# A change to a kernel

A Trainium2 kernel in Tile. Each change is traced through the code before it is run; then its result is given, and at the end why.

## The inputs

From the reference program:

~~~python
D_MODEL = 1024
BATCH = 1
SEQ = 512
DEPTH = 2
GRID_W = 64
CTX_LEN = 256
MIX_WIDTH = D_MODEL
RET_WIDTH = MIX_WIDTH // 2
POOL_WIDTH = MIX_WIDTH - RET_WIDTH
RET_HEADS = 4
RET_HEAD_DIM = RET_WIDTH // RET_HEADS
RET_CHUNK = 128
POOL_WINDOWS = (2, 4, 8, 16)
POOL_GROUPS = len(POOL_WINDOWS)
POOL_GROUP_DIM = POOL_WIDTH // POOL_GROUPS
IN_PROJ_WIDTH = 4 * RET_WIDTH + POOL_WIDTH
IN_PROJ_SPLITS = (RET_WIDTH, 2 * RET_WIDTH, 3 * RET_WIDTH, 4 * RET_WIDTH)
N_GROUPS = 4
EXPERTS_PER_GROUP = 8
N_EXPERTS = N_GROUPS * EXPERTS_PER_GROUP
TOP_K = 2
EXPERT_FF = D_MODEL // 2
MOE_BLOCK = 128
ROPE_BASE = 10000.0
NORM_EPS = 1e-6
kernel_name = "hybrid_retention_pool_hmoe_dit"
_drawn_inputs = setup_inputs
def setup_inputs(seed: int = 0) -> dict:
    key = jax.random.key(seed)
    ks = jax.random.split(key, 24)
    f32 = jnp.float32
    def nrm(k, shape, scale):
        return jax.random.normal(k, shape, f32) * scale
    gamma0 = 1.0 - 2.0 ** (-5.0 - np.arange(RET_HEADS, dtype=np.float32))
    logit0 = jnp.asarray(np.log(gamma0 / (1.0 - gamma0)), f32)
    return {
        "x": nrm(ks[0], (BATCH, SEQ, D_MODEL), 1.0),
        "c": nrm(ks[1], (BATCH, D_MODEL), 1.0),
        "ctx": nrm(ks[2], (BATCH, CTX_LEN, D_MODEL), 1.0),
        "c_ctx": nrm(ks[3], (D_MODEL,), 1.0),
        "ada_w": nrm(ks[4], (DEPTH, D_MODEL, 6 * D_MODEL), 0.5 * D_MODEL ** -0.5),
        "ada_b": nrm(ks[5], (DEPTH, 6 * D_MODEL), 0.02),
        "norm1_g": 1.0 + nrm(ks[6], (DEPTH, D_MODEL), 0.1),
        "w_in": nrm(ks[7], (DEPTH, D_MODEL, IN_PROJ_WIDTH), D_MODEL ** -0.5),
        "decay_fwd": logit0[None, :] + nrm(ks[8], (DEPTH, RET_HEADS), 0.05),
        "decay_bwd": logit0[None, :] + nrm(ks[9], (DEPTH, RET_HEADS), 0.05),
        "pool_w": nrm(ks[10], (DEPTH, POOL_GROUPS, POOL_GROUP_DIM, POOL_GROUP_DIM), POOL_GROUP_DIM ** -0.5),
        "pool_scale": 1.0 + nrm(ks[11], (DEPTH, POOL_WIDTH), 0.1),
        "w_out": nrm(ks[12], (DEPTH, MIX_WIDTH, D_MODEL), MIX_WIDTH ** -0.5),
        "norm2_g": 1.0 + nrm(ks[13], (DEPTH, D_MODEL), 0.1),
        "router_g_w": nrm(ks[14], (DEPTH, D_MODEL, N_GROUPS), D_MODEL ** -0.5),
        "router_g_b": nrm(ks[15], (DEPTH, N_GROUPS), 0.01),
        "router_e_w": nrm(ks[16], (DEPTH, D_MODEL, N_EXPERTS), D_MODEL ** -0.5),
        "router_e_b": nrm(ks[17], (DEPTH, N_EXPERTS), 0.01),
        "exp_w_gate": nrm(ks[18], (DEPTH, N_EXPERTS, D_MODEL, EXPERT_FF), D_MODEL ** -0.5),
        "exp_w_up": nrm(ks[19], (DEPTH, N_EXPERTS, D_MODEL, EXPERT_FF), D_MODEL ** -0.5),
        "exp_w_down": nrm(ks[20], (DEPTH, N_EXPERTS, EXPERT_FF, D_MODEL), EXPERT_FF ** -0.5),
        "final_norm_g": 1.0 + nrm(ks[21], (D_MODEL,), 0.1),
    }
def setup_inputs(seed=0):
    import zlib
    import numpy as np
    out = dict(_drawn_inputs(seed))
    spreads = {}
    factors = {'router_g_b': 32.017, 'router_e_b': 6.64}
    for name, (base, spread) in spreads.items():
        noise = np.random.default_rng([zlib.crc32(name.encode()), seed]).standard_normal(out[name].shape)
        drawn = base * np.exp(spread * noise) if base else spread * noise
        out[name] = __import__('jax').numpy.asarray(drawn.astype(out[name].dtype))
    for name, factor in factors.items():
        out[name] = (out[name] * factor).astype(out[name].dtype)
    return out
~~~

## The kernel

This version passes the check below. Parts that the changes do not touch are left out, as marked.

~~~python
import math
from contextlib import ExitStack
import concourse.bass as bass
import concourse.tile as tile
from concourse import mybir
from concourse._compat import with_exitstack
F32 = mybir.dt.float32
F16 = mybir.dt.float16
BF16 = mybir.dt.bfloat16
I32 = mybir.dt.int32
U32 = mybir.dt.uint32
AF = mybir.ActivationFunctionType
# ... lines 13 to 20 left out
KC = 8
NE = 32
FF = 512
CAP = 96
# ... lines 25 to 36 left out
def kernel_body(ctx: ExitStack, tc: tile.TileContext, a: dict, out: bass.AP):
    nc = tc.nc
    pc = ctx.enter_context(tc.tile_pool(name="const", bufs=1))
# ... lines 40 to 50 left out
    def W(shape, dt, name="wt"):
        return pw.tile(shape, dt, name=name, tag="W")
# ... lines 53 to 56 left out
    V, A, Q, T = nc.vector, nc.scalar, nc.gpsimd, nc.tensor
    modr = [pd.tile([6, 2, D], F32, name=f"modr{l}") for l in range(DEPTH)]
    xs = [pd.tile([6 * 128, D], F32, name=f"xs{l}") for l in range(DEPTH)]
    hs = [pd.tile([(6 - 2 * l) * 128, 2 * D], F16, name=f"hs{l}") for l in range(DEPTH)]
# ... lines 61 to 85 left out
    for n in ADA_PE:
        ada_plan[0][n].append(pk.pop(0))
    for n in ADA_DVE:
        ada_plan[0][n].append(mk.pop(0))
    assert not pk and not mk
    mk = [(1, s, q) for s in range(2, 6) for q in range(4)]
    ada_plan.append([[mod_item(*mk[n - 4])] if n > 3 else [] for n in range(20)])
    for l in range(DEPTH):
        if l:
            items += [win_item(l, g, hf) for g in (4, 0) for hf in range(2)]
        else:
            for n in (0, 1, "w0", 2, 3, "w1", 4, 5, 6, 7):
                items.append(win_item(0, 4, int(n[1])) if isinstance(n, str) else ada_item(0, 0, n))
        for n in range(20):
            mi, sub = divmod(n, 4)
            if sub < 2 and l <= mi < 4:
                items.append(win_item(l, MATS[mi + 1], sub))
            if mi == 4 and sub >= 2:
                items.append(wout_item(l, 0, sub - 2))
# ... lines 105 to 107 left out
        for e in range(1, NE):
            order += [(e + 1, 0), (e, 2), (e + 1, 1)] if e + 1 < NE else [(e, 2)]
# ... lines 110 to 119 left out
    def get(*key):
# ... lines 121 to 124 left out
        t = raws.pop(key)
# ... lines 126 to 139 left out
    for j in range(2):
        t = G([128, 2, D], F32, "x")
        nc.sync.dma_start(out=t, in_=x_src[j * 256:(j + 1) * 256, :].rearrange("(t p) d -> p t d", p=128))
        xt.append(t)
# ... lines 144 to 177 left out
    ones16 = pc.tile([128, 128], F16, name="ones16")
    V.memset(ones16, 1.0)
    tri16 = pc.tile([128, 128], F16, name="tri16")
    ident16 = pc.tile([128, 128], F16, name="ident16")
    zero16 = pc.tile([1, 128], F16, name="zero16")
# ... lines 183 to 194 left out
        V.tensor_tensor(u, u, dec, op=ALU.max)
        A.activation(u, u, AF.Exp, scale=-1.0)
        V.tensor_scalar(z, u, 2.0, None, op0=ALU.add)
        V.reciprocal(z, z)
        V.tensor_tensor(z, z, u, op=ALU.mult)
        V.tensor_tensor(z2, z, z, op=ALU.mult)
# ... lines 201 to 206 left out
        V.tensor_tensor(acc, acc, z, op=ALU.mult)
        V.tensor_scalar(lg, dec, 0.0, None, op0=ALU.min)
        V.scalar_tensor_tensor(lg, acc, -2.0, lg, op0=ALU.mult, op1=ALU.add)
        V.tensor_scalar(nlg, lg, -1.0, None, op0=ALU.mult)
        V.tensor_scalar(lg128, lg, 128.0, None, op0=ALU.mult)
# ... lines 212 to 218 left out
    def ada_chunk(l, s, c):
# ... lines 220 to 235 left out
        if s == 0:
            V.tensor_copy(bt, pt)
            ada_late.append((l, c // 2, bt))
            return
        nc.sync.dma_start(out=bt, in_=a["adab1"])
        V.tensor_tensor(bt, pt, bt, op=ALU.add)
# ... lines 242 to 253 left out
    def mod_chunk(l, sec, q):
# ... lines 255 to 275 left out
        if q == 3:
            mod_done.append((l, sec, nv))
    mod_done = []
    def mod_sums(keep=0):
        while len(mod_done) > keep:
            l, sec, nv = mod_done.pop(0)
            acc = accs.pop((l, sec))
# ... lines 283 to 295 left out
            bt, gt = adabg.pop((l, sec))
# ... lines 297 to 313 left out
    def ada_columns():
        while ada_late:
            l, q, bt = ada_late.pop(0)
# ... lines 317 to 340 left out
        V.scalar_tensor_tensor(lo, t, WS, hi, op0=ALU.mult, op1=ALU.subtract)
    convs = {}
    def conv_w(kind, l, g, hf):
        if hf == 0:
            convs[kind, l, g] = (G([128, KC, 512], F16, "whi"), G([128, KC, 512], F16, "wlo"))
# ... lines 346 to 355 left out
        (eng or V).tensor_tensor(lo, src, hi, op=ALU.subtract)
    SEGS = ((0, 0, 4), (1, 4, 2))
    def x_transpose(xtiles, v, chunks, dst):
        nt = SEGS[v][2]
# ... lines 360 to 366 left out
    def alloc_hT():
        return (G([128, KC, 512], F16, "hTh"), G([128, KC, 512], F16, "hTl"), G([128, 2, KC, 256], F16, "hTc"))
    mod_pend = []
    def mod_flush(keep=0):
        while len(mod_pend) > keep:
            lo, tmp, hi, eng = mod_pend.pop(0)
            eng.tensor_tensor(lo, tmp, hi, op=ALU.subtract)
    def modulate(l, hT, src, v, c, in_sbuf):
# ... lines 375 to 388 left out
        mod_pend.append((lo, tmp, hi, Q if c % 2 else V))
        mod_flush(2)
    def x_transpose_mod(l, xtiles, hT, v, chunks=range(KC)):
        nt = SEGS[v][2]
# ... lines 393 to 410 left out
        (eng or V).tensor_scalar(late[0], late[0], late[1], None, op0=ALU.mult)
    def proj_T(hT, wt, col, do_ctx=True, do_lat=True):
        hTh, hTl, hTc = hT
        hi, lo = wt
# ... lines 415 to 425 left out
    def pool_lat(hT, wt, pls, chunks, groups=range(4)):
        hi, lo = wt
# ... lines 428 to 431 left out
    def proj_v(hT, wt, vt):
        hTh, hTl, hTc = hT
        hi, lo = wt
        sl = slice(256, 384)
        for t0, nt in ((0, 4), (4, 2)):
# ... lines 437 to 471 left out
        V.tensor_tensor(dm, dm, ident, op=ALU.add)
# ... lines 473 to 477 left out
        for t0, nt in ((0, 4), (4, 2)):
# ... lines 479 to 501 left out
    def ret_scores(job):
# ... lines 503 to 505 left out
        for t0, nt in job["segs"]:
# ... lines 507 to 512 left out
            job["sw"].append(sw)
        for d, t0, nt in ((0, 0, 4), (1, 0, 4), (0, 5, 1), (1, 4, 1)):
# ... lines 515 to 519 left out
    def ret_o(job):
        vt, gt, rt1, sg_ = job["vt"], job["gt"], job["rt1"], job["st"]
        job["sq"], job["og"] = [], []
        for (t0, nt), sw in zip(job["segs"], job["sw"]):
# ... lines 524 to 540 left out
            job["sq"].append(sq)
            job["og"].append(og)
# ... lines 543 to 545 left out
        for (t0, nt), sq in zip(job["segs"], job["sq"]):
# ... lines 547 to 549 left out
        nt = sum(n for _, n in job["segs"])
# ... lines 551 to 556 left out
        for (t0, nt), og in zip(job["segs"], job["og"]):
# ... lines 558 to 564 left out
    def pool_front(l, g, pl, pcx):
        w = WINS[g]
        nt = 808 if pcx is not None else 528
# ... lines 568 to 571 left out
        if pcx is not None:
            streams.append((544, 256, pcx, 512))
# ... lines 574 to 607 left out
    def mixer(l, hT, ctx_out, pls):
        mix = (G([128, KC, 512], F16, "mixh"), G([128, KC, 512], F16, "mixl"),
               G([128, 2, KC, 256], F16, "mixc") if ctx_out else None)
# ... lines 611 to 623 left out
        wt = convs.pop(("win", l, 4))
        backs = []
        fronts = [lambda pcx, g=g: backs.append(pool_front(l, g, pls[g], pcx)) for g in range(4)]
        pcs = [None] * 4
        for g in range(4):
            if ctx_out:
                pcs[g] = proj_T(hT, wt, g, do_lat=False)[1]
            if g == 2:
                if ctx_out:
                    pool_mm(backs.pop(0), mix, pwt)
# ... lines 634 to 637 left out
        def pool_step(h, sub):
            if h == 0:
                if backs:
                    pool_mm(backs.pop(0), mix, pwt)
# ... lines 642 to 646 left out
        for h in range(H):
            wt = convs.pop(("win", l, h))
# ... lines 649 to 654 left out
            pl, pcx = proj_T(hT, wt, 1)
# ... lines 656 to 660 left out
            pl, pcx = proj_T(hT, wt, 0, do_ctx=ctx_out)
# ... lines 662 to 668 left out
            proj_v(hT, wt, vt)
# ... lines 670 to 673 left out
            pl, pcx = proj_T(hT, wt, 3, do_ctx=ctx_out)
# ... lines 675 to 683 left out
    def out_and_route(l, mix, job, nt):
        mh, ml, mc = mix
        nv = 2 if nt > 4 else 1
        wts = [convs.pop(("wout", l, 0))]
# ... lines 688 to 713 left out
        def resid(i, n, eng):
            v = 0 if i < 4 else 1
            pyt = pys.pop((i, n))[0]
# ... lines 717 to 720 left out
        def norm2(i, last):
# ... lines 722 to 724 left out
            if i % 2 == 0:
                h2.append(G([128, 2, 2, D], F16, f"h2_{i // 2}"))
            ht = h2[i // 2]
            for n in range(2):
# ... lines 729 to 732 left out
                if last and n == 0:
# ... lines 734 to 736 left out
                    lows.append(conv_hi(l, 1, 0, 0))
# ... lines 738 to 774 left out
        def rt_logits(i):
            V.scalar_tensor_tensor(rt.L[:, i, 0:36], prs.pop(i)[:, 0:36], ssx[i], rba[:, 0 if i < 4 else 1, :],
# ... lines 777 to 779 left out
        def router_load():
# ... lines 781 to 785 left out
            rcol.append(t)
# ... lines 787 to 802 left out
        def load_rows(v):
            if v == 0:
                rows.append(R([128, nv, D], F32, "modrow"))
# ... lines 806 to 808 left out
            rows.append(t)
# ... lines 810 to 825 left out
        wts.append(convs.pop(("wout", l, 1)))
# ... lines 827 to 831 left out
        for i in range(nt):
# ... lines 833 to 835 left out
            if i > 1 and lastt:
                rt_tr(i - 1, (0, 1))
                new_conv(l, 0, 2)
                lows.append(conv_hi(l, 0, 2, 0))
# ... lines 840 to 842 left out
            if lastt:
                conv_lo(lows.pop())
# ... lines 845 to 889 left out
        pe = W([128, nt, CAP], F16, "pe")
        rt.choose(i, [lambda j=j: make_sel(pe, rt.posm[:, :, 0:1], (j,), V) for j in range(i)])
# ... lines 892 to 894 left out
        make_sel(pe, rt.posm[:, :, 0:1], (i,), V)
# ... lines 896 to 898 left out
        conv_lo(lows.pop())
        return h2, rt, (pe, g0)
    class Route:
        def __init__(self, l, nt):
# ... lines 903 to 907 left out
            self.oh = W([128, nt, 32], F16, "roh")
            self.v4 = pc.tile([128, nt, 32, 4], F16, name=f"rv{l}", tag="rv")
            self.posm = pc.tile([128, nt, 32], F32, name=f"rp{l}", tag="rp")
# ... lines 911 to 915 left out
        def choose(self, i, between=()):
# ... lines 917 to 920 left out
            def gap():
                if between:
                    between.pop(0)()
# ... lines 924 to 939 left out
        def positions(self, i0, i1):
# ... lines 941 to 946 left out
            V.scalar_tensor_tensor(self.posm[:, i0:i1], pos, 1.0, oh[:, i0:i1], op0=ALU.add, op1=ALU.mult)
        def slots(self):
# ... lines 949 to 952 left out
            rs = W([128, 2, nt, 32], F16, "rtok")
            V.tensor_tensor(o2, oh, o1, op=ALU.subtract)
            self.ph = []
            for k, o in enumerate((o1, o2)):
                V.tensor_tensor(t1, self.posm, o, op=ALU.mult)
                V.tensor_reduce(ps[:, :, k], t1, axis=AX.X, op=ALU.add)
                V.tensor_tensor(rs[:, k], o, tv, op=ALU.mult)
                ph = W([128, nt, CAP], F16, "ph")
                make_sel(ph, ps[:, :, k:k + 1], range(nt), V)
                self.ph.append(ph)
# ... lines 963 to 978 left out
        def values(self):
# ... lines 980 to 995 left out
            for k, (o, w) in enumerate(((o1, w1), (o2, w2))):
                V.scalar_tensor_tensor(tv, o, VS, bc(w), op0=ALU.mult, op1=ALU.mult)
                rs.append(W([128, nt, 3, 32], F16, "rwt"))
# ... lines 999 to 1034 left out
    def make_sel(dst, posb, tiles, eng=None):
        for i in tiles:
            (eng or Q).tensor_scalar(dst[:, i, :], iot1, posb[:, i, :], None, op0=ALU.is_equal)
# ... lines 1038 to 1052 left out
    def gather_last(h2, pe, nt, pts):
        gather_mm(h2, pe, nt, (nt - 1,), pts)
        xh = W([128, KC, CAP], F16, "xh")
        xl = W([128, KC, CAP], F16, "xl")
# ... lines 1057 to 1064 left out
    def turn(xg):
        out = []
        for r in range(2):
            pt = pp.tile([128, KC, CAP], F16, name="pgx", tag="P")
# ... lines 1069 to 1071 left out
            out.append(pt)
        return out
    def turned(pts):
        xh = W([128, KC, CAP], F16, "xh")
        xl = W([128, KC, CAP], F16, "xl")
# ... lines 1077 to 1107 left out
    def act_split(sg):
        at = W([128, 2, 2, CAP], F16, "at")
# ... lines 1110 to 1116 left out
        for f in range(2):
            mm3(pt[0:CAP, :], at[:, 0, f, :], at[:, 1, f, :], hi[:, f, sl], lo[:, f, sl], f == 0, False)
        for f in range(2, 4):
            T.matmul(pt[0:CAP, :], lhsT=sg[:, f, :], rhs=raw[:, f - 2, sl], start=False, stop=(f == 3))
        return pt
    def down_out(pt, wcol, yt, n):
        A.activation(yt[0:CAP, n * 512:(n + 1) * 512], pt[0:CAP, :], AF.Copy, scale=wcol)
    def gate_rows(yg, ctx, g2r, nv):
        if nv == 1:
            return [g2r[0:CAP, 0, n * 512:(n + 1) * 512] for n in range(2)]
        gn = yg[0:CAP, 1, :]
        Q.tensor_scalar(gn, g2r[0:CAP, 1, :], ctx, None, op0=ALU.mult)
        Q.tensor_tensor(gn, gn, g2r[0:CAP, 0, :], op=ALU.add)
        return [gn[:, n * 512:(n + 1) * 512] for n in range(2)]
    def scatter(l, yg, si, gs, eng):
        yt = yg[:, 0, :]
        for n in range(2):
            yn = yt[0:CAP, n * 512:(n + 1) * 512]
            eng.tensor_tensor(yn, yn, gs[n], op=ALU.mult)
        scatter_rows(l, yg, si)
    def scatter_rows(l, yg, si):
        Q.indirect_dma_start(
            out=xs[l], out_offset=bass.IndirectOffsetOnAxis(ap=si, axis=0),
            in_=yg[0:si.shape[0], 0, :], in_offset=None, bounds_check=6 * 128 - 1, oob_is_err=False,
            compute_op=ALU.add)
    natives = {}
    def new_conv(l, e, m):
        if m == 2:
            t = G([128, 2, 2, 1024], F16, "wd")
            convs[l, e, m] = (t[:, 0], t[:, 1])
            return
        convs[l, e, m] = (G([128, KC, 512], F16, "whi"), G([128, KC, 512], F16, "wlo"))
    def conv_e(l, e, m, hf):
        if hf == 0:
            new_conv(l, e, m)
        hi, lo = convs[l, e, m]
        t = get("exp", l, e, m, hf)
        k_ = 4 if m < 2 else 2
        conv_half(t, hi[:, k_ * hf:k_ * hf + k_, :], lo[:, k_ * hf:k_ * hf + k_, :])
        pump()
    def conv_hi(l, e, m, hf):
        k_ = 4 if m < 2 else 2
        sl = slice(k_ * hf, k_ * hf + k_)
        hi, lo = convs[l, e, m]
        t = get("exp", l, e, m, hf)
        A.activation(hi[:, sl, :], t, AF.Copy, scale=WS)
        return lo[:, sl, :], t, hi[:, sl, :]
    def conv_lo(low):
        lo, t, hi = low
        V.scalar_tensor_tensor(lo, t, WS, hi, op0=ALU.mult, op1=ALU.subtract)
        pump()
    def moe(l, h2, rt, pe0, nt, post_load=None):
        nv = 2 if nt > 4 else 1
        posm, v4 = rt.posm, rt.v4
        def overflow_blocks():
            _, vals = nc.values_load_multi_w_load_instructions(
                rt.novi[0:1, 0:1], engines=mybir.ALL_ENGINES, min_val=0, max_val=16)
            nov = vals[0]
            bc = pc.tile([128, 6], F32, name=f"bc{l}")
            eix = pc.tile([1, 1], I32, name=f"eix{l}")
            V.memset(bc[:, 0:1], -1.0)
            with tc.If(nov > 0):
                with tc.For_i(0, nov) as _i:
                    V.tensor_scalar(bc[:, 0:1], bc[:, 0:1], 1.0, None, op0=ALU.add)
                    cmp, eq = rt.ov[:, 3], rt.ov[:, 4]
                    V.tensor_scalar(cmp, rt.cum, bc[:, 0:1], None, op0=ALU.is_le)
                    V.tensor_reduce(bc[:, 1:2], cmp, axis=AX.X, op=ALU.add)
                    V.tensor_tensor(cmp, cmp, rt.nb, op=ALU.mult)
                    V.tensor_reduce(bc[:, 2:3], cmp, axis=AX.X, op=ALU.add)
                    V.tensor_tensor(bc[:, 3:4], bc[:, 0:1], bc[:, 2:3], op=ALU.subtract)
                    V.tensor_scalar(bc[:, 3:4], bc[:, 3:4], 1.0, float(CAP), op0=ALU.add, op1=ALU.mult)
                    V.tensor_scalar(eq, iot32, bc[:, 1:2], None, op0=ALU.is_equal)
                    V.tensor_copy(eix, bc[0:1, 1:2])
                    _, ev = nc.values_load_multi_w_load_instructions(
                        eix[0:1, 0:1], engines=[ET.SP], min_val=0, max_val=NE - 1)
                    ev = ev[0]
                    eqb = eq.unsqueeze(1).to_broadcast([128, nt, 32])
                    wt = W([128, 512], F32, "pm2")
                    pm = wt[:, 0:nt * 32].rearrange("p (t e) -> p t e", e=32)
                    pb, vf = wt[:, 256:256 + nt].unsqueeze(2), wt[:, 264:264 + nt]
# ... lines 1197 to 1203 stand in the diff
                        V.tensor_copy(vb[:, :, q], vf)
                    pe = W([128, nt, CAP], F16, "pe")
                    make_sel(pe, pb, range(nt))
                    sv, si = slot_vals(pe, lambda i: vb[:, i, :], nt)
                    fetch(l, xg[:, 0], si[:, :1])
                    xe = turned(turn(xg[:, 0]))
                    rawb = R([128, 2048], F32, "raw")
                    wb = [G([128, 4096], F16, n) for n in ("whi", "wlo")]
                    def weights(m):
                        hi, lo = (w.rearrange("p (c n) -> p c n", c=KC if m < 2 else 4) for w in wb)
                        nm = ("exp_w_gate", "exp_w_up", "exp_w_down")[m]
                        rr, k_ = (512, 4) if m < 2 else (256, 2)
                        for hf in range(2):
                            raw = rawb.rearrange("p (c n) -> p c n", c=k_)
                            nc.sync.dma_start(out=raw, in_=a[nm][l, bass.ds(ev, 1), hf * rr:(hf + 1) * rr, :].rearrange(
                                "a (p c) f -> p (a c) f" if m < 2 else "a (c p) f -> p (a c) f", p=128))
                            conv_half(raw, hi[:, k_ * hf:k_ * hf + k_, :], lo[:, k_ * hf:k_ * hf + k_, :])
                        return hi, lo
                    pgt = P([128, 4, CAP], "pgate")
                    gate_up(weights(0), xe, pgt)
                    sg = act_gate(pgt)
                    put = P([128, 4, CAP], "pup")
                    gate_up(weights(1), xe, put)
                    act_mult(put, sg)
                    V.tensor_scalar(sg[:, 2:4], sg[:, 2:4], IWS, None, op0=ALU.mult)
                    at = W([128, 2, 4, CAP], F16, "atf")
                    split(at[:, 0], at[:, 1], sg)
                    hi, lo = weights(2)
                    yg = G([128, 2, D], F32, "ye")
                    gs = gate_rows(yg, sv[0:CAP, 3:4], g2r, nv)
                    for n in range(2):
                        pt = P([128, 512], "pdn")
                        sl = slice(n * 512, (n + 1) * 512)
                        for f in range(4):
# ... lines 1238 to 1244 stand in the diff
                eng.dma_start(out=xl[i // 2][:, i % 2, :], in_=xs[l][i * 128:(i + 1) * 128, :])
        def sel_transposed(pe):
            pt = P([128, 512], "pst")
            for i in range(4):
                T.matmul(pt[0:CAP, i * 128:(i + 1) * 128], lhsT=pe[:, i, :], rhs=ident16, start=True, stop=True)
            t = W([128, 512], F16, "selT")
            A.copy(t[0:CAP], pt[0:CAP])
            return t
        def last_down(w, raw, at, sg, yg, e, gs):
            yh = G([128, 2, D], F16, "yh")
            for n in range(2):
                sl = slice(n * 512, (n + 1) * 512)
                pt = down_mm(w, raw, at, sg, n)
                yn = yg[0:CAP, 0, sl]
                V.scalar_tensor_tensor(yn, pt[0:CAP, :], rt.sv[0:CAP, 0, e:e + 1], gs[n], op0=ALU.mult, op1=ALU.mult)
                A.activation(yh[0:CAP, 0, sl], yn, AF.Copy)
                (V if n else Q).tensor_tensor(yh[0:CAP, 1, sl], yn, yh[0:CAP, 0, sl], op=ALU.subtract)
            return yh
        def add_last(selT, yh):
            for i in range(4):
                for n in range(2):
                    sl = slice(n * 512, (n + 1) * 512)
                    pt = P([128, 512], "pcm")
                    for r in range(2):
                        T.matmul(pt, lhsT=selT[0:CAP, i * 128:(i + 1) * 128], rhs=yh[0:CAP, r, sl],
                                 start=(r == 0), stop=(r == 1))
                    xx = xl[i // 2][:, i % 2, sl]
                    V.tensor_tensor(xx, pt, xx, op=ALU.add)
        st["depth"] = NR
        lows = []
        def hi_(e, m, hf):
            if hf == 0:
                new_conv(l, e, m)
            lows.append(conv_hi(l, e, m, hf))
        def lo_():
            conv_lo(lows.pop(0))
        def native(e):
            natives[l, e] = get("exp", l, e, 2, 1)
        def weight(e):
            return rt.sv[0:CAP, 0, e:e + 1]
        def slot(e):
            return rt.si[:, e:e + 1]
        yes = [G([128, 2, D], F32, "ye") for _ in range(2)]
        for t in yes:
            Q.memset(t[CAP:128, 0], 0.0)
        def rows_of(e):
            yg = yes[e % 2]
            return yg, gate_rows(yg, rt.sv[0:CAP, 1, e:e + 1], g2r, nv)
        xg = G([128, 2, 2 * D], F16, "xg")
        Q.memset(xg.bitcast(F32), 0.0)
        pe, g0 = pe0
        xe = gather_last(h2, pe, nt, g0)
        pgt = P([128, 4, CAP], "pgate")
        gate_up(convs.pop((l, 0, 0)), xe, pgt)
        rt.slots()
        for e in (1, 2):
            fetch(l, xg[:, e % 2], slot(e))
        hi_(1, 0, 1)
        sg = act_gate(pgt)
        g2r = mod_rows(l, 3, nv, False)
        if nv == 2:
            Q.tensor_tensor(g2r[:, 1, :], g2r[:, 1, :], g2r[:, 0, :], op=ALU.subtract)
        put = P([128, 4, CAP], "pup")
        gate_up(convs.pop((l, 0, 1)), xe, put)
        lo_()
        hi_(1, 1, 0)
        xe = turned(turn(xg[:, 1]))
# ... lines 1312 to 1318 stand in the diff
            at = act_split(sg)
            if lows:
                lo_()
# ... lines 1322 to 1332 stand in the diff
                next(vals)
# ... lines 1334 to 1340 stand in the diff
            gate_up(convs.pop((l, e + 1, 0)), xe, pgt)
            if nx2:
                for hf in range(2):
                    hi_(e + 2, 0, hf)
                    lo_()
                    if e == 0:
                        next(vals)
            sg = act_gate(pgt)
            hi_(e + 1, 2, 0)
            native(e + 1)
            lo_()
            if nx2:
                pt = down_mm(w, raw, at, sgd, 0)
                down_out(pt, weight(e), yg[:, 0, :], 0)
                hi_(e + 2, 1, 0)
                pt = down_mm(w, raw, at, sgd, 1)
                down_out(pt, weight(e), yg[:, 0, :], 1)
                scatter(l, yg, slot(e), gs, Q)
                xn = turned(turn(xg[:, e % 2]))
                lo_()
                hi_(e + 2, 1, 1)
                if e == 0:
                    fetch(l, xg[:, 1], slot(3))
                if e + 4 < NE:
                    fetch(l, xg[:, e % 2], slot(e + 4))
            else:
                yh = last_down(w, raw, at, sgd, yg, e, gs)
                scatter_rows(l, yg, slot(e))
            put = P([128, 4, CAP], "pup")
            gate_up(convs.pop((l, e + 1, 1)), xe, put)
            xe = xn
# ... lines 1372 to 1378 stand in the diff
            conv_w("win", 1, 4, 1)
        yh = last_down(w, raw, at, sgd, yg, NE - 1, gs)
        if l == 0:
            scatter_rows(l, yg, slot(NE - 1))
        add_last(sels[1], yh)
        return xl
    iot1 = pc.tile([128, CAP], F16, name="iot1")
    st["depth"] = NR
    pump()
    dtabs = decay_tables()
    next(dtabs)
    norm_in_place(xt)
    V.tensor_scalar(iot1, iot[:, 0:CAP], 1.0, None, op0=ALU.add)
    V.tensor_scalar(tri16, dtab, 0.0, None, op0=ALU.is_gt)
    V.tensor_copy(ident16, ident)
    V.tensor_scalar(dpos, dtab, 0.0, None, op0=ALU.max)
    V.tensor_scalar(dneg, dtab, -1.0, 0.0, op0=ALU.mult, op1=ALU.max)
    xT = [G([128, 4, 512], F32, "xTl") for _ in range(2)]
    x_transpose(xt, 0, range(4), xT)
    hT = alloc_hT()
    def quarter(q):
        for c in (2 * q, 2 * q + 1):
            ada_chunk(0, 0, c)
    def columns(q):
        ada_columns()
        for c in (2 * q, 2 * q + 1):
            modulate(0, hT, xT[c // 4][:, c % 4, :], 0, c, True)
    next(dtabs, None)
    quarter(0)
    wt = convs["win", 0, 4] = (G([128, KC, 512], F16, "whi"), G([128, KC, 512], F16, "wlo"))
    raw = get("win", 0, 4, 0)
    A.activation(wt[0][:, 0:2, :], raw[:, 0:2, :], AF.Copy, scale=WS)
    columns(0)
    V.scalar_tensor_tensor(wt[1][:, 0:2, :], raw[:, 0:2, :], WS, wt[0][:, 0:2, :], op0=ALU.mult, op1=ALU.subtract)
    mod_flush()
    conv_half(raw[:, 2:4, :], wt[0][:, 2:4, :], wt[1][:, 2:4, :])
    pump()
    pls = [P([128, 512], "pjl") for _ in range(4)]
    xc = G([128, 2, D], F32, "x")
    nc.sync.dma_start(out=xc, in_=c_src.rearrange("(t p) d -> p t d", p=128))
    xTc = G([128, KC, 256], F32, "xTc")
    for q in range(1, 4):
        pool_lat(hT, wt, pls, (2 * q - 2,))
        if q < 3:
            x_transpose(xt, 0, (2 * q + 2, 2 * q + 3), xT)
        else:
            x_transpose([xc], 1, range(2), [xTc])
            x_transpose([xc], 1, range(2, 4), [xTc])
        quarter(q)
        if q == 3:
            x_transpose([xc], 1, range(4, 6), [xTc])
        if q == 2:
            st["depth"] = 5
        pool_lat(hT, wt, pls, (2 * q - 1,), (0, 1))
        columns(q)
        mod_flush()
        pool_lat(hT, wt, pls, (2 * q - 1,), (2, 3))
        if q == 1:
            conv_w("win", 0, 4, 1)
        if q == 2:
            norm_in_place([xc])
        if q == 3:
            x_transpose([xc], 1, range(6, KC), [xTc])
    nc.sync.dma_start(out=par, in_=a["par"])
    nc.sync.dma_start(out=cf[:, CF0:], in_=a["cf"][:, CF0:])
    for c in (KC - 2, KC - 1):
        pool_lat(hT, wt, pls, (c,))
        for k in range(4 * (c - 6), 4 * (c - 6) + 4):
            modulate(0, hT, xTc[:, k, :], 1, k, True)
    mod_flush()
    st["depth"] = 4
    mix, job = mixer(0, hT, True, pls)
    h2, rt, pe0 = out_and_route(0, mix, job, 6)
    xt = moe(0, h2, rt, pe0, 6)
    xt.append(G([128, 2, D], F32, "x"))
    nc.sync.dma_start(out=xt[2], in_=xs[0][512:768, :].rearrange("(t p) d -> p t d", p=128))
    norm_in_place(xt[:2])
    hT = alloc_hT()
    x_transpose_mod(1, xt[:2], hT, 0)
    norm_in_place(xt[2:])
# ... lines 1459 to 1469 left out
    def load_fg():
        fg.append(G([128, D], F32, "fg"))
# ... lines 1472 to 1559 left out
~~~

## The check

Each version is built for the chip and then run in the instruction-level simulator with its race detector on. The run must end, and the outputs must be finite and agree with the reference within bounds. A version can fail by a data race, a semaphore race, a deadlock, NaN or inf, wrong values, a read of memory that it has not written, or a refusal by the build. The simulator fills memory that was never written with NaN and refuses most reads of bytes that still belong to an earlier tile. Tile gives a tile its slot at its first write; tiles of one tag take their slots in the order in which the code first writes them, while other ready work may be reordered; a deadlock over slots is found when the kernel is built.

## Change 1, to the kernel above

~~~diff
--- before.py
+++ after.py
@@ -1197,7 +1197,7 @@
                     V.tensor_tensor(pm, posm, eqb, op=ALU.mult)
                     V.tensor_reduce(pb[:, :, 0], pm, axis=AX.X, op=ALU.add)
                     V.tensor_scalar(pb[:, :, 0], pb[:, :, 0], bc[:, 3:4], None, op0=ALU.subtract)
-                    vb = W([128, nt, 4], F16, "vb2")
+                    vb = wt[:, 288:288 + 2 * nt].bitcast(F16).rearrange("p (t q) -> p t q", q=4)
                     for q in range(4):
                         V.tensor_tensor(pm, v4[:, :, :, q], eqb, op=ALU.mult)
                         V.tensor_reduce(vf, pm, axis=AX.X, op=ALU.add)
@@ -1238,7 +1238,6 @@
                             mm3(pt[0:CAP, :], at[:, 0, f, :], at[:, 1, f, :], hi[:, f, sl], lo[:, f, sl], f == 0, f == 3)
                         down_out(pt, sv[0:CAP, 1:2], yg[:, 0, :], n)
                     scatter(l, yg, si[0:CAP, :1], gs, V)
-                load_latent(nc.gpsimd)
         xl = []
         def load_latent(eng=nc.sync):
             for i in range(4):
@@ -1312,7 +1311,6 @@
         lo_()
         hi_(1, 1, 1)
         vals = rt.values()
-        pes = {}
         for e in range(NE):
             nx, nx2 = e + 1 < NE, e + 2 < NE
             act_mult(put, sg)
@@ -1322,11 +1320,10 @@
             sgd = sg
             w, raw = convs.pop((l, e, 2)), natives.pop((l, e))
             yg, gs = rows_of(e)
-            if e == NE - 2:
+            if e == NE - 4:
                 st["depth"] = NR - 2
-            if NE - 5 <= e < NE - 3:
-                pes[e + 4] = W([128, nt, CAP], F16, "pe")
-                make_sel(pes[e + 4], posm[:, :, e + 3:e + 4], range(4))
+            if e == NE - 3:
+                overflow_blocks()
             if not nx:
                 break
             if e == 0:
@@ -1334,7 +1331,11 @@
             if e == NE - 2:
                 xl += [G([128, 2, D], F32, "xl") for _ in range(2)]
                 load_latent()
-                sels = [sel_transposed(pes.pop(k)) for k in (NE - 1, NE)]
+                sels = []
+                for k in (NE - 2, NE - 1):
+                    pe = W([128, nt, CAP], F16, "pe")
+                    make_sel(pe, posm[:, :, k:k + 1], range(4), V)
+                    sels.append(sel_transposed(pe))
                 if post_load:
                     post_load()
             pgt = P([128, 4, CAP], "pgate")
@@ -1372,7 +1373,6 @@
             if e == 8:
                 rt.overflow()
         add_last(sels[0], yh)
-        overflow_blocks()
         if l == 0:
             st["depth"] = 4
             conv_w("win", 1, 4, 0)
~~~

### Trace

1. The diff, hunk by hunk.
 - (a) `vb` leaves W and becomes a bitcast slice of `wt` (the `pm2` tile).
 - (b) The reload `load_latent(nc.gpsimd)` inside `tc.If` goes.
 - (c) The dictionary `pes` goes.
 - (d) `st["depth"] = NR - 2` moves from e=30 to e=28. The early `pes` tiles go. `overflow_blocks()` is called at e=29.
 - (e) At e=30 the two selection tiles are made on V and then transposed.
 - (f) The later `overflow_blocks()` call goes.

2. Hunk (a), bytes. `wt` is `[128, 512]` F32. With nt=6, `pm` takes columns 0..191, `pb` 256..261, `vf` 264..269 and `vb` 288..299. With nt=4, `vb` takes 288..295. Twelve F32 words are 24 F16 values, which `"p (t q) -> p t q", q=4` turns into [128,6,4], the old shape. Nothing overlaps, and the start at byte 1152 is aligned for F16.
 Who writes `vb` before `slot_vals(pe, lambda i: vb[:, i, :], nt)`? `V.tensor_copy(vb[:, :, q], vf)` for q=0..3 covers every element. The source and destination of that copy are disjoint SBUF words starting in one quadrant. The slice is a legal F16 matmul operand.

3. Hunk (b), values. The old reload was needed because overflow rows reached `xs[l]` after `xl` had been loaded at e=30. Does the new order put every overflow row in `xs` before the load? `overflow_blocks()` runs in trip 29; `load_latent()` stands in trip 30, after it in program order. `xs` is a Tile DRAM tile (`pd.tile`), so Tile orders the sync loads behind the tracked writes of the indirect DMAs, those inside the `If` included.
 Trip 29 still has nx2 true (31 < 32), so its `scatter` also precedes the load. `xl` then holds experts 0..29 plus overflow. Expert 30 comes in by `add_last(sels[0], yh)` and expert 31 by `add_last(sels[1], yh)`. Each is counted once.
 `xs` also receives expert 30 through `scatter_rows` after the load, and expert 31 when l=0. The context rows read later from `xs[0][512:768]` are complete.

4. Hunk (e), indices. The old keys NE-1 and NE came from e=27 and 28, with columns e+3 = 30 and 31. The new loop uses k=30 and 31 as columns, so they match. Only tiles 0..3 are written, and `sel_transposed` reads `pe[:, i, :]` for i in range(4), so nothing unwritten is read. The Vector form of `make_sel` takes F16 `iot1` and an F32 per-partition scalar, which is legal. Rebinding `pe` in `moe` harms nothing: its earlier use in `gather_last` is already traced.

5. Hunk (d): does the overflow block destroy `xg` rows that are still needed? It runs `fetch(l, xg[:, 0], si[:, :1])`.
 - Before trip 0: expert 1 goes to half 1 and expert 2 to half 0.
 - Trip 0 turns half 0 (expert 2), then fetches 3 into half 1 and 4 into half 0.
 - Trip 10 turns half 0 (expert 12) and fetches 14.
 - Trip 27 turns half 1 (expert 29) and fetches 31 there, since 27+4 < 32.
 - Trip 28 turns half 0 (expert 30) and fetches nothing.
 At the call in trip 29, half 0 is spent and half 1 holds expert 31, which trip 29 turns after the block. Only half 0 is overwritten. NE-3 being odd makes this safe.

6. Are the block's other inputs ready at trip 29? `rt.overflow()` runs at e=8 and `rt.values()` is advanced in trip 0. `g2r` and `xg` are assigned in `moe` before the loop, and `load_latent` is no longer referenced by the block. The block's `xe`, `sg`, `at`, `put` and `yg` are locals of the nested function, so the outer names still denote expert 29 and 30 data.

7. Slots: the `If` is a discrete unit, so anything live across it stays held. In G at the call: `xg`, two `yes`, the hi/lo pairs of (30,0) and (30,1), `wd` of 29, and `g2r`. That is 1+2+4+1+1 = 9. The block adds `whi`, `wlo` and a third `ye`, making 12.
 What does the ordinary loop demand? At `hi_(e + 2, 1, 0)`: pairs (e+1,1), (e+2,0), (e+2,1) = 6, `wd` of e and e+1 = 2, `xg`, two `ye`, `g2r`. Also 12.
 If G shares one tag, as `W` does with `tag="W"`, the block asks for nothing new; most G tiles are 8 KiB per partition, which suits that. If instead `ye` were its own tag with two slots, the third could never be freed inside the block and the build would find a deadlock. Lines 40 to 50 and 53 to 56 are left out, so this stays a risk.

8. W at the call: outer `xe` pair, `sg`, `at` = 4 held. Early in the block `wt` and `pe` make 6. Formerly `sg`, `at` and one `selT` were held (3), plus `wt`, `vb`, `pe`: also 6. Dropping `vb` cancels the extra outer tile there. Later, the inner `xe` pair and `sg` make 7 plus whatever `slot_vals` holds, one above before. The old trips 28 and 29 held two `pes` beside `xe`, `sg` and `at` when `act_gate` wrote its tile, also 7. The slot count is in omitted lines.

9. R: the block needs `rawb` while the native half of expert 29 is held. The old call likewise stood with the native half of 31 and the layer-1 prefetches under `NR - 2`. Lowering the depth in trip 28 leaves six `get` calls in that trip (two for (30,0), one for (29,2), one native, two for (30,1)) to drain prefetch before trip 29. This matches the earlier budget as far as printed lines show.

10. PSUM: `act_mult(put, sg)` has consumed `put` before the call and `pgt` is not yet written, so no accumulator of the loop straddles the block. The removed call of hunk (f) takes only its own Tile-generated waits with it; Tile regenerates them at the new place.
 One more read: the block's scatter uses `si[0:CAP, :1]`, so `yg[0:si.shape[0], 0, :]` is 96 rows, all written by `down_out`. The unzeroed rows 96..127 of the third `ye` are not read.

11. Weighing. Values, indices and order agree, and no certain fault was found. The riskiest new access is the block's fetch into `xg[:, 0]` in mid-loop, closed by `if e + 4 < NE:`, which leaves half 0 unused after trip 28. The residual risk is a slot deadlock in G, W or R, whose counts are not printed; the matching peaks of 11 and 6 point to a fit. The forecast is a pass.

Verdict before the run: it passes the check (chance of passing: 74 in 100).

### Result

The version passed the check. It also gave the right result on a Trainium2 chip.

## Why change 1 passed

A near version deadlocked:

~~~text
DeadlockException: Deadlock detected!
Tile pm2_12185 (needed by I-12153, BassTileConditionalBlock from kernel.py::1178) is waiting for a slot of tag 'W' of pool 'w' (bufs=10); only 4 of that tag's slots are held (by at_12128, sg_11966, xh_12021, xl_12022), but this control-flow block can't start until as many are free as its body uses.
If the tiles on a line above must be live at the same time, raise bufs= for their tag or give some of them another tag.
  line 1556, in kernel: with tile.TileContext(nc) as tc:
~~~

From that version to this one:

~~~diff
--- before.py
+++ after.py
@@ -1198,5 +1198,5 @@
                     V.tensor_reduce(pb[:, :, 0], pm, axis=AX.X, op=ALU.add)
                     V.tensor_scalar(pb[:, :, 0], pb[:, :, 0], bc[:, 3:4], None, op0=ALU.subtract)
-                    vb = W([128, nt, 4], F16, "vb2")
+                    vb = wt[:, 288:288 + 2 * nt].bitcast(F16).rearrange("p (t q) -> p t q", q=4)
                     for q in range(4):
                         V.tensor_tensor(pm, v4[:, :, :, q], eqb, op=ALU.mult)
~~~

The easiest break was the supply of `W` slots for the moved `overflow_blocks()`. The deciding rule comes from the near version's message: the conditional block "can't start until as many are free as its body uses". Tag `W` has `bufs=10`, and at the new place `at`, `sg`, `xh` and `xl` hold four, leaving six. The wait was for `pm2`, the block's first `W` tile.

The printed body takes `pm2`, `vb2`, `pe`, `xh`, `xl` and `atf`, six tiles. `act_gate` likely adds one, since the message lists an `sg` under that tag. That makes seven against six free. The body of `slot_vals` is left out; a count of none there fits the message and the pass.

The line `vb = wt[:, 288:288 + 2 * nt].bitcast(F16)` removes one tile, so by that count six are needed and six are free. The two versions differ only in that line. The bytes are sound: `pm` ends at column 191, `vf` ends at 269 at most, and four copies fill all of `vb`.

In the kernel before the change the call stood after the loop, where by the printed lines `sg`, `at` and one `selT` were held. Seven were free, so the body with `vb2` fitted. The run on a chip also gave the right result.

The trace in hindsight. Step 8 decided it: "Dropping `vb` cancels the extra outer tile there" is the true reason, and its four held tiles are those the message lists. It counted live peaks, however, whereas the message speaks of what the body uses before the block starts.

Step 11 is false in "the matching peaks of 11 and 6": step 7 counts 12 in `G`, and step 8 itself reached 7 in `W`, one above the old call. Step 11 also ranks the `xg[:, 0]` fetch as the riskiest access, although the near version failed on `W`.

The slot doubts of steps 7, 8 and 9 rested on left-out pool lines and on `slot_vals`; the pass settles that all three fit. The recounts of steps 2, 3 and 5 hold.

To carry over. When a Tile conditional block is moved to a place where more tiles of a tag are held, compare the free slots of that tag there with the tiles of that tag that the block's body first writes, if these are no more than `bufs`, since the block waits for their slots before it starts.
